# A change to a kernel

A Trainium2 kernel in Tile for eight cores. Each change is traced through the code before it is run; then its result is given, and at the end why.

## The inputs

From the reference program:

~~~python
D_MODEL = 2048
BATCH = 1
SEQ = 512
DEPTH = 1
CHUNK = 64
Q_BLOCK = 128
N_MIXERS = 3
N_HEADS = 4
HEAD_DIM = 256
ATTN_WIDTH = N_HEADS * HEAD_DIM
DIFF_QK_DIM = HEAD_DIM // 2
D_FF = -(-8 * D_MODEL // (3 * 256)) * 256
RMS_EPS = 1e-6
DIFF_EPS = 1e-5
ALIBI_MAX_EXP = 8.0
HI = lax.Precision.HIGHEST
kernel_name = "chunk_causal_hybrid_fox_stickbreak_diffattn"
_drawn_inputs = setup_float32
def setup_float32(seed: int = 0) -> dict:
    key = jax.random.key(0)
    keys = jax.random.split(key, 20)
    D, H, A = D_MODEL, N_HEADS, ATTN_WIDTH
    n_fox = len(range(0, DEPTH, N_MIXERS))
    n_sb = len(range(1, DEPTH, N_MIXERS))
    n_diff = len(range(2, DEPTH, N_MIXERS))
    def nrm(i, shape, scale):
        return jax.random.normal(keys[i], shape, jnp.float32) * scale
    return {
        "x": nrm(0, (BATCH, SEQ, D), 1.0),
        "norm_mix": 1.0 + nrm(1, (DEPTH, D), 0.02),
        "fox_w_in": nrm(2, (n_fox, D, 3 * A + H), D ** -0.5),
        "fox_b_f": 2.0 + nrm(3, (n_fox, H), 0.5),
        "fox_w_out": nrm(4, (n_fox, A, D), A ** -0.5),
        "sb_w_in": nrm(5, (n_sb, D, 3 * A), D ** -0.5),
        "sb_w_out": nrm(6, (n_sb, A, D), A ** -0.5),
        "diff_w_in": nrm(7, (n_diff, D, 3 * A), D ** -0.5),
        "diff_lambda_q1": nrm(8, (n_diff, DIFF_QK_DIM), 0.1),
        "diff_lambda_k1": nrm(9, (n_diff, DIFF_QK_DIM), 0.1),
        "diff_lambda_q2": nrm(10, (n_diff, DIFF_QK_DIM), 0.1),
        "diff_lambda_k2": nrm(11, (n_diff, DIFF_QK_DIM), 0.1),
        "diff_subln": 1.0 + nrm(12, (n_diff, HEAD_DIM), 0.02),
        "diff_w_out": nrm(13, (n_diff, A, D), A ** -0.5),
        "norm_ffn": 1.0 + nrm(14, (DEPTH, D), 0.02),
        "ffn_w_gate_up": nrm(15, (DEPTH, D, 2 * D_FF), D ** -0.5),
        "ffn_w_down": nrm(16, (DEPTH, D_FF, D), D_FF ** -0.5),
        "final_norm": 1.0 + nrm(17, (D,), 0.02),
    }
def setup_float32(seed=0):
    import zlib
    import numpy as np
    out = dict(_drawn_inputs(seed))
    spreads = {}
    factors = {'norm_mix': 4.331, 'norm_ffn': 4.0, 'final_norm': 2.822}
    for name, (base, spread) in spreads.items():
        noise = np.random.default_rng([zlib.crc32(name.encode()), seed]).standard_normal(out[name].shape)
        drawn = base * np.exp(spread * noise) if base else spread * noise
        out[name] = __import__('jax').numpy.asarray(drawn.astype(out[name].dtype))
    for name, factor in factors.items():
        out[name] = (out[name] * factor).astype(out[name].dtype)
    return out
def setup_inputs():
    return {k: jnp.asarray(v).astype(jnp.bfloat16) for k, v in setup_float32(0).items()}
~~~

## The kernel

This version passes the check below.

~~~python
from concourse import bass, mybir
from concourse.replica_groups import get_hbm_peer
BF = mybir.dt.bfloat16
F32 = mybir.dt.float32
F32R = mybir.dt.float32r
I32 = mybir.dt.int32
ACTF = mybir.ActivationFunctionType
ALU = mybir.AluOpType
AX = mybir.AxisListType
ET = mybir.EngineType
POOL = ET.Pool
C8 = ("core_a", "core_b", "hbm")
RG = [list(range(8))]
D, S, A, DFF = 2048, 512, 1024, 5632
FS = DFF // 8
NB, BR = 2, 256
P = 128
NEG = -1.0e30
def input_shard_spec():
    return {
        "x": (None, None, C8),
        "norm_mix": (None, C8),
        "fox_w_out": (None, None, C8),
        "ffn_w_down": (None, None, C8),
        "norm_ffn": (None, C8),
        "final_norm": (C8,),
    }
def kernel(tc, ins, outs):
    nc = tc.nc
    out = outs[0]
    SYNC = mybir.DependencyInfo(mybir.DependencyClass.Sync, mybir.DependencyReason.DATA)
    NOSYNC = mybir.DependencyInfo(mybir.DependencyClass.NoSync, mybir.DependencyReason.DATA)
    with (
        tc.sbuf_pool(name="sb", bufs=1) as sb,
        tc.sbuf_pool(name="wk", bufs=2) as wk,
        tc.psum_pool(name="pm", bufs=2) as pm,
        tc.psum_pool(name="pa", bufs=2) as pa,
        tc.psum_pool(name="pg", bufs=4) as pg,
    ):
        def T(shape, dt, name):
            return sb.tile(shape, dt, name=name)
        def bank(dt=F32, pool=pm, tag="mm", name="ps"):
            return pool.tile([P, 2048 // mybir.dt.size(dt)], dt, name=name, tag=tag)
        def after(inst, *deps):
            for d in deps:
                tc.add_manual_dep(inst.ins, d.ins.name, SYNC, reason="order")
        first = {}
        def mm(o, lhsT, rhs, owner, stop=False):
            f = first.get(id(owner))
            i = nc.tensor.matmul(o, lhsT=lhsT, rhs=rhs, start=f is None, stop=stop, skip_group_check=True)
            first.setdefault(id(owner), (i, owner))
            return i
        def rsqrt(v, n, name):
            h = T([P, n], F32, name + "h")
            u = T([P, n], F32, name + "u")
            nc.vector.tensor_scalar(u[:], v, 1.0 / D, 1e-6, ALU.mult, ALU.add)
            y = T([P, n], F32, name + "y")
            yi = y[:].bitcast(I32)
            nc.vector.tensor_scalar(yi, u[:].bitcast(I32), 1, None, ALU.logical_shift_right)
            nc.vector.tensor_scalar(h[:], u[:], -0.5, None, ALU.mult)
            nc.vector.tensor_scalar(yi, yi, -1.0, float(0x5F3759DF), ALU.mult, ALU.add)
            t = T([P, n], F32, name + "t")
            for _ in range(2):
                if n == 1:
                    nc.vector.scalar_tensor_tensor(out=t[:], in0=y[:], scalar=h[:], in1=y[:], op0=ALU.mult, op1=ALU.mult)
                else:
                    nc.vector.tensor_tensor(out=t[:], in0=y[:], in1=y[:], op=ALU.mult)
                    nc.vector.tensor_tensor(out=t[:], in0=t[:], in1=h[:], op=ALU.mult)
                nc.vector.scalar_tensor_tensor(out=y[:], in0=t[:], scalar=1.5, in1=y[:], op0=ALU.add, op1=ALU.mult)
            return y
        pidv = nc.vector.partition_id()
        par = pidv % 2
        npar = (pidv + 1) % 2
        hd = pidv // 2
        pid = nc.sync.partition_id()
        xs = T([P, 4, 256], BF, "xs")
        xv = ins["x"][0].rearrange("(t p) c -> p t c", p=P)
        gmT = T([P, 2], BF, "gmT")
        gfb = T([P, 2], BF, "gfb")
        bfb = T([P, 4], BF, "bfb")
        nc.scalar.dma_start(out=xs[:, 0:2, :], in_=xv[:, 0:2, :])
        nc.scalar.dma_start(out=gmT[:], in_=ins["norm_mix"][0].rearrange("(k c) -> c k", c=P))
        nc.scalar.dma_start(out=xs[:, 2:4, :], in_=xv[:, 2:4, :])
        nc.scalar.dma_start(out=bfb[:], in_=ins["fox_b_f"][0:1, :].broadcast_to([P, 4]))
        warm = T([P, 512], BF, "warm")
        nc.vector.memset(warm[:], 0.0)
        identb = T([P, P], BF, "identb")
        nc.gpsimd.memset(identb[:], 0.0)
        nc.gpsimd.affine_select(out=identb[:], in_=identb[:], compare_op=ALU.not_equal, fill=1.0, base=0, pattern=[[-1, P]], channel_multiplier=1)
        identr = T([P, P], F32R, "identr")
        nc.vector.tensor_copy(identr[:], identb[:])
        ident16 = T([P, P], F32R, "ident16")
        nc.vector.tensor_scalar(ident16[:], identb[:], -16.0, None, ALU.mult)
        maskl = T([P, 3 * P], BF, "maskl")
        nc.gpsimd.memset(maskl[:], 0.0)
        nc.gpsimd.affine_select(out=maskl[:], in_=maskl[:], compare_op=ALU.is_ge, fill=NEG, base=P, pattern=[[-1, 3 * P]], channel_multiplier=1)
        maskn = maskl[:, P:2 * P]
        onesb = T([P, 1], BF, "onesb")
        nc.vector.memset(onesb[:], 1.0)
        wm = [T([P, 8, 256], BF, "wm0")]
        wm1 = [T([P, 4, 256], BF, f"wm1{r}") for r in range(2)]
        wv = [T([P, 8, P], BF, f"wv{a}") for a in range(2)]
        wf = T([P, 2, 4], BF, "wf")
        wout = T([P, 8, 256], BF, "wout")
        gfin = T([P, 256], BF, "gfin")
        wga = [T([P, 8, 256], BF, f"wga{a}") for a in range(2)]
        wx = [T([P, 8, 768], BF, f"wx{a}") for a in range(2)]
        wub = [T([P, 8, 384], BF, f"wub{a}") for a in range(2)]
        wd = [w[:] for w in (wga[0], wga[1], wout, wm[0])]
        wd5 = wv[0][:].rearrange("p r c -> p (r c)").rearrange("p (j c) -> p j c", j=4)
        def wdown(t, r):
            return wd5[:, r] if t == 5 else wm1[r // 4][:, r % 4] if t == 4 else wd[t][:, r]
        xTs = [[T([P, BR], BF, f"xTs{b}{a}") for a in range(2)] for b in range(NB)]
        xT = [[T([P, 8, BR], BF, f"xT{b}{a}") for a in range(2)] for b in range(NB)]
        s1_s = T([P, 4, 5], F32, "s1_s")
        s1 = T([P, 8, 20], F32, "s1")
        QK = [T([P, 2, 2, BR], F32R, f"QK{b}") for b in range(NB)]
        V = T([P, 4, P], BF, "V")
        Qs = T([P, 2, P], F32R, "Qs")
        VP = T([P, 4, P], BF, "VP")
        OTs = [T([P, BR], BF, f"OTs{b}") for b in range(NB)]
        OT = [T([P, 8, BR], BF, f"OT{b}") for b in range(NB)]
        hs = [[T([P, BR], BF, f"hs{b}{a}") for a in range(2)] for b in range(NB)]
        hT = [T([P, 2, 8, S], BF, "hT")]
        hT = hT[0]
        st_s = [T([P, 2], F32, f"sts{b}") for b in range(NB)]
        st = [T([P, 8, 2], F32, f"st{b}") for b in range(NB)]
        acg = [T([P, 8, S], BF, f"acg{t}") for t in range(5)]
        acp = T([P, BR], BF, "acp")
        ac5 = T([P, 8, BR], BF, "ac5")
        fs_s = [T([P, 1 + i // 3], F32, f"fss{i}") for i in range(4)]
        fs = [T([P, 8, 1 + i // 3], F32, f"fs{i}") for i in range(4)]
        o_g = [xT[i // 2][i % 2][:].rearrange("p a b -> p (a b)").rearrange("p (r c) -> p r c", r=8) for i in range(4)]
        flat = lambda x: [y for z in x for y in (flat(z) if isinstance(z, list) else [z])]
        shared = flat([xT, s1, QK, VP, OT, hT, st, acg, acp, ac5, fs])
        win = ins["fox_w_in"][0].rearrange("(r a p) c -> a p r c", a=2, p=P)
        wgu_v = ins["ffn_w_gate_up"][0].rearrange("(r a p) c -> a p r c", a=2, p=P)
        wd_v = ins["ffn_w_down"][0].rearrange("(r q) c -> q r c", q=FS)
        moff = (pid % 2) * A + (pid // 2) * 256
        def load(o, i, *deps):
            d = nc.sync.dma_start(out=o, in_=i)
            after(d, *deps)
            return d
        with (
            tc.collective(replica_groups=RG, shared_outs=[t[:] for t in shared], sems=40) as cc,
            tc.manual_schedule(),
        ):
            semi = iter(cc.sems)
            lslot, lsrc = next(semi), []
            def gather(dst, src, pat="R p f -> S p R f", group=None, local=False):
                if group is not None:
                    if not group:
                        group.update(sem=next(semi), n=0, dst=[])
                    group["n"] += cc.remote_dma_broadcast_einops(dst, src, remote_sem=group["sem"], repeat=pat)
                    group["dst"].append(dst)
                    return
                sem = next(semi)
                lsem = lslot if local else None
                n = cc.remote_dma_broadcast_einops(dst, src, remote_sem=sem, repeat=pat, local_sem=lsem)
                if local:
                    lsrc.append(src)
                    if len(lsrc) == 4:
                        cc.wait_inc(lsem, 4 * nc.gpsimd.remote_dma_broadcast_local_sem_inc, acquire_for_writing=lsrc)
                cc.wait_inc(sem, n, acquire=[dst])
            def arrive(group):
                cc.wait_inc(group["sem"], group["n"], acquire=group["dst"])
            load(wm[0][:], win[0, :, :, bass.ds(moff, 256)])
            load(wf[:], ins["fox_w_in"][0].rearrange("(r a p) c -> r p a c", a=2, p=P)[bass.ds(pid, 1), :, :, 3 * A:3 * A + 4].rearrange("r p a c -> (r p) a c"))
            pw = bank(name="pw", pool=pg, tag="gu")
            def keep_warm(n, w=512):
                for _ in range(n):
                    nc.tensor.matmul(pw[:, 0:w], lhsT=warm[:, 0:P], rhs=warm[:, 0:w], start=True, stop=True)
            nc.scalar.preload_act_table_set("natural_log_exp_and_others")
            epsb = T([P, 1], F32, "epsb")
            nc.vector.memset(epsb[:], 1e-6)
            ssa = T([P, 2], F32, "ssa")
            gmf = T([P, 2], F32, "gmf")
            nc.vector.tensor_copy(gmf[:], gmT[:])
            ev = [[None] * 2 for _ in range(NB)]
            pxs = [None] * NB
            s1_group = {}
            for b in range(NB):
                px = pxs[b] = [bank(BF, name="px", pool=(pa, pm)[b], tag=("at", "mm")[b]) for _ in range(2)]
                for a in range(2):
                    for i in range(2):
                        nc.tensor.transpose(px[a][:, P * i:P * i + P], xs[:, 2 * b + i, P * a:P * a + P], identb[:])
                keep_warm(4 - 2 * b, 128)
                for a in range(2):
                    ev[b][a] = nc.vector.tensor_scalar(xTs[b][a][:], px[a][:, 0:BR], gmf[:, a:a + 1], None, ALU.mult)
                    if b == 0 and a == 0:
                        for i in range(2):
                            gather(xT[0][0][:, :, P * i:P * i + P], xTs[0][0][:, P * i:P * i + P])
                    elif b == 0:
                        gather(xT[0][a][:], xTs[0][a][:], group=s1_group)
            xsT = [[None, T([P, BR], BF, "xsT01")], [T([P, BR], BF, f"xsT1{a}") for a in range(2)]]
            jk = wk.tile([P, 256], BF, name="jk", tag="jk")
            jv = wk.tile([P, 256], BF, name="jv", tag="jk")
            for i in range(2):
                nc.scalar.activation(out=jk[:], in_=xs[:, i, :], func=ACTF.Square, accum_out=ssa[:, i:i + 1])
                nc.vector.tensor_tensor_reduce(out=jv[:], in0=xs[:, 2 + i, :], in1=xs[:, 2 + i, :], scale=1.0, scalar=0.0, op0=ALU.mult, op1=ALU.add, accum_out=s1_s[:, 2 + i, 4:5])
            nc.vector.tensor_copy(s1_s[:, 0:2, 4], ssa[:])
            for b, a in ((0, 1), (1, 0), (1, 1)):
                nc.scalar.copy(xsT[b][a][:], pxs[b][a][:, 0:BR])
            keep_warm(2)
            keep_warm(1, 128)
            pf = bank(name="pf", pool=pa, tag="at")
            for i in range(4):
                for a in range(2):
                    mm(pf[:, 4 * i:4 * i + 4], xTs[i // 2][a][:, P * (i % 2):P * (i % 2) + P], wf[:, a, :], pf, a == 1)
            sev = nc.vector.tensor_copy(s1_s[:, :, 0:4], pf[:, 0:16].rearrange("p (i c) -> p i c", i=4))
            gather(s1[:], s1_s[:].rearrange("p i c -> p (i c)"), group=s1_group)
            arrive(s1_group)
            for rh in range(2):
                load(wm1[rh][:], win[1, :, 4 * rh:4 * rh + 4, bass.ds(moff, 256)], *([] if rh else [sev]))
            rb = T([P, S], F32, "rb")
            pq = [None, None]
            qev = [None, None]
            def qk_part(b, a, hf, ks=range(8), c=slice(0, BR)):
                if pq[b] is None:
                    pq[b] = [bank(name="pq", pool=pg, tag="gu") for _ in range(2)]
                for k in ks:
                    w = wm[0][:, k] if a == 0 else wm1[k // 4][:, k % 4]
                    mm(pq[b][hf][:, c], w[:, P * hf:P * hf + P], xT[b][a][:, k, c], pq[b][hf], a == 1 and k == 7)
            def qk_half(b, a):
                for hf in range(2):
                    qk_part(b, a, hf)
            def qk_send(b):
                for hf in range(2):
                    qev[b] = nc.vector.tensor_tensor(out=QK[b][:, bass.ds(par, 1), hf, :], in0=pq[b][hf][:, 0:BR].unsqueeze(1), in1=rb[:, BR * b:BR * b + BR].unsqueeze(1), op=ALU.mult)
                sem = next(semi)
                for arm in tc.SwitchCoreId(engines=[POOL], n=128):
                    peer = get_hbm_peer(arm.pa)
                    s = arm.logical % 2
                    cc.remote_dma(QK[b][:, s], QK[b][:, s], remote_sem=sem, pid=peer.peer_pid, routing_id=peer.peer_routing_id, dma_engine_mask=peer.peer_dma_mask)
                cc.wait_inc(sem, 16, acquire=[QK[b][:]])
            pvs = [None, None]
            def v_part(b, a, i):
                if a == 0 and i == 0:
                    pvs[b] = [bank(name="pv") for _ in range(2)]
                for k in range(8):
                    mm(pvs[b][i][:, 0:P], xT[b][a][:, k, P * i:P * i + P], wv[a][:, k, :], pvs[b][i], a == 1 and k == 7)
            def v_half(b, a):
                for i in range(2):
                    v_part(b, a, i)
            def v_rows(b, i):
                o, p, r = V[:, 2 * b + i, :], pvs[b][i][:, 0:P], r1f[:, 2 * b + i:2 * b + i + 1]
                return nc.scalar.activation(out=o, in_=p, func=ACTF.Copy, scale=r)
            def bcast(cols, n, ident=identr):
                pb = bank(name="pb", pool=pa, tag="at")
                for i in range(n):
                    nc.tensor.matmul(pb[:, P * i:P * i + P], lhsT=cols[:, i:i + 1].broadcast_to([P, P]), rhs=ident[:], start=True, stop=True, skip_group_check=True)
                return pb
            for i in range(2):
                for hf in range(2):
                    qk_part(0, 0, hf, c=slice(P * i, P * i + P))
            sr = T([P, 4, 5], F32, "sr")
            sri = nc.vector.tensor_reduce(out=sr[:].rearrange("p i c -> p (i c)"), in_=s1[:].rearrange("p r i -> p i r"), axis=AX.X, op=ALU.add)
            gather(xT[1][0][:], xTs[1][0][:], local=True)
            after(cc.last_trigger, sri)
            for rh in range(2):
                load(wv[0][:, 4 * rh:4 * rh + 4], win[0, :, 4 * rh:4 * rh + 4, bass.ds(2 * A + pid * P, P)], *([] if rh else [sri]))
            r1 = T([P, 4], F32R, "r1")
            lnv = T([P, 4], F32, "lnv")
            nc.scalar.activation(out=lnv[:], in_=sr[:, :, 4], func=ACTF.Ln, bias=epsb[:], scale=1.0 / D)
            nc.scalar.activation(out=r1[:], in_=lnv[:], func=ACTF.Exp, scale=-0.5)
            r1f = r1[:].bitcast(F32)
            pb = bcast(r1, 4)
            bff = T([P, 4], F32, "bff")
            nc.vector.tensor_copy(bff[:], bfb[:])
            bfo = T([P, 1], F32, "bfo")
            nc.vector.tensor_copy(bfo[:], bff[:, bass.ds(hd, 1)])
            z = T([P, 4], F32, "z")
            nc.vector.tensor_tensor(out=z[:].unsqueeze(2), in0=sr[:, :, bass.ds(hd, 1)], in1=r1[:].unsqueeze(2), op=ALU.mult)
            nc.vector.tensor_scalar(z[:], z[:], bfo[:], None, ALU.add)
            na = T([P, 4], F32, "na")
            nc.vector.scalar_tensor_tensor(out=na[:], in0=z[:], scalar=-1.0, in1=z[:], op0=ALU.mult, op1=ALU.min)
            nc.scalar.activation(out=na[:], in_=na[:], func=ACTF.Exp)
            nc.scalar.activation(out=na[:], in_=na[:], func=ACTF.Ln, bias=1.0)
            nc.scalar.preload_act_table_set("exp_and_others")
            nc.vector.tensor_copy(rb[:], pb[:])
            ls = T([P, 4], F32R, "ls")
            nc.vector.scalar_tensor_tensor(out=ls[:], in0=z[:], scalar=0.0, in1=na[:], op0=ALU.min, op1=ALU.subtract)
            Y3 = T([P, S], F32, "Y3")
            Yx = T([P, 3 * P], F32, "Yx")
            Y = [Yx[:, 0:P], Yx[:, P:3 * P]]
            def cum():
                p = bcast(ls, 4, ident16)
                nc.vector.tensor_tensor_scan(Y3[:, 0:BR], warm[:, 0:BR], p[:, 0:BR], 0.0, ALU.add, ALU.add)
                nc.vector.tensor_tensor(out=Y[0], in0=Y3[:, 0:P], in1=maskn, op=ALU.add)
                i = nc.vector.tensor_tensor(out=Y[1], in0=Y3[:, 0:BR], in1=maskl[:, 0:BR], op=ALU.add)
                nc.scalar.copy(lsb[:], p[:, BR:S])
                return i
            lsb = T([P, BR], F32, "lsb")
            def cum_late():
                nc.vector.tensor_tensor_scan(Y3[:, BR:S], warm[:, 0:BR], lsb[:], Y3[:, BR - 1:BR], ALU.add, ALU.add)
                nc.vector.tensor_tensor(out=Y3[:, BR:S], in0=Y3[:, BR:S], in1=maskl[:, bass.ds(npar * P, BR)], op=ALU.add)
            sev0 = []
            def scores(b, i):
                qt = 3 if b else i
                W = P * (qt + 1)
                ps = bank(name="ps", pool=pg, tag="gu")
                for kb in range(b + 1):
                    kw = min(BR, W - BR * kb)
                    for hf in range(2):
                        q = Qs[:, hf, :] if b else QK[b][:, 0, hf, P * i:P * i + P]
                        mm(ps[:, BR * kb:BR * kb + kw], q, QK[kb][:, 1, hf, 0:kw], ps, hf == 1)
                yt = Y3[:] if b else Y[qt]
                sf = wk.tile([P, 512], F32, name="sf", tag="tg")
                m = wk.tile([P, 1], F32, name="m")
                nc.vector.tensor_tensor_reduce(out=sf[:, 0:W], in0=ps[:, 0:W], in1=yt, scale=1.0 / 16, scalar=-3.0e38, op0=ALU.add, op1=ALU.max, accum_out=m[:])
                sev0.append(nc.vector.tensor_scalar(m[:], m[:], -1.0, None, ALU.mult))
                return qt, W, sf, m
            def expo(sc):
                qt, W, sf, m = sc
                pe = wk.tile([P, 512], BF, name="pe", tag="pe")
                l = wk.tile([P, 1], F32, name="l")
                nc.scalar.activation(out=pe[:, 0:W], in_=sf[:, 0:W], func=ACTF.Exp, bias=m[:], accum_out=l[:])
                return qt, W, pe, l
            def normalise(sc):
                qt, W, pe, l = sc
                nc.vector.reciprocal(l[:], l[:])
                nc.vector.tensor_scalar(pe[:, 0:W], pe[:, 0:W], l[:], None, ALU.mult)
            def p_rows(sc):
                qt, W, pe, l = sc
                pp = bank(BF, name="pp", pool=pa, tag="at")
                for kb in range(qt + 1):
                    nc.tensor.transpose(pp[:, P * kb:P * kb + P], pe[:, P * kb:P * kb + P], identb[:])
                pT = wk.tile([P, 4, P], BF, name="pT")
                nc.vector.tensor_copy(pT[:, 0:qt + 1, :].rearrange("p a b -> p (a b)"), pp[:, 0:W])
                return pT
            oev = [None, None]
            def pv_mm(b, pTs):
                po = bank(name="po")
                if b == 0:
                    for i in range(2):
                        for kb in range(i + 1):
                            mm(po[:, P * i:P * i + P], V[:, kb, :], pTs[i][:, kb, :], po, kb == i)
                    oev[b] = nc.scalar.copy(OTs[b][:], po[:, 0:BR])
                else:
                    for i, v in enumerate((V, VP)):
                        for kb in range(4):
                            mm(po[:, P * i:P * i + P], v[:, kb, :], pTs[0][:, kb, :], po, kb == 3)
                    for i, h in enumerate((par, npar)):
                        oev[b] = nc.vector.tensor_copy(OTs[b][:, bass.ds(h * P, P)], po[:, P * i:P * i + P])
                gather(OT[b][:], OTs[b][:], local=b == 0)
            def v_send():
                sem = next(semi)
                for arm in tc.SwitchCoreId(engines=[POOL], n=128):
                    peer = get_hbm_peer(arm.pa)
                    cc.remote_dma(VP[:], V[:], remote_sem=sem, pid=peer.peer_pid, routing_id=peer.peer_routing_id, dma_engine_mask=peer.peer_dma_mask)
                cc.wait_inc(sem, 16, acquire=[VP[:]])
            xhi = [T([P, 2, BR], BF, f"xhi{b}") for b in range(NB)]
            r2c = [None, None]
            r2b = T([P, S], F32, "r2b")
            stv = [None, None]
            hev = [[None] * 2 for _ in range(NB)]
            def outproj(b):
                sq = wk.tile([P, 2, BR], BF, name="sq")
                pys = [bank(name="py", pool=pg, tag="gu") for _ in range(2)]
                for a, py in enumerate(pys):
                    if (b, a) == (0, 0):
                        for i in range(2):
                            mm(py[:, P * i:P * i + P], xs[:, i, P * a:P * a + P], identb[:], py, False)
                    for r in range(8):
                        if b == 0:
                            mm(py[:, 0:BR], wout[:, r, P * a:P * a + P], OT[b][:, r, :], py, r == 7)
                        else:
                            o = OT[b][:].rearrange("p (h s) (f c) -> p h f s c", s=2, f=2)[:, r // 2, r % 2]
                            mm(py[:, 0:BR].rearrange("p (s c) -> p s c", s=2), wout[:, r, P * a:P * a + P], o, py, r == 7)
                    if b or a:
                        xf = wk.tile([P, 512], F32, name="xf", tag="tg")
                        nc.vector.tensor_tensor(out=xf[:, 0:BR], in0=py[:, 0:BR], in1=xsT[b][a][:], op=ALU.add)
                        py = xf
                    hev[b][a] = nc.scalar.activation(out=hs[b][a][:], in_=py[:, 0:BR], func=ACTF.Copy, scale=gff[:, a:a + 1])
                    gather(hT[:, a, :, BR * b:BR * b + BR], hs[b][a][:], local=a == 0 and b == 0)
                    yield
                    nc.scalar.activation(out=sq[:, a, :], in_=py[:, 0:BR], func=ACTF.Square)
                    nc.vector.tensor_copy(xhi[b][:, a, :], py[:, 0:BR])
                    yield sq
            def stats_send(b, sq):
                pst = bank(name="pst", pool=pa, tag="at")
                for i in range(2):
                    for a in range(2):
                        mm(pst[:, i:i + 1], sq[:, a, P * i:P * i + P], onesb[:], pst, a == 1)
                stv[b] = nc.vector.tensor_copy(st_s[b][:], pst[:, 0:2])
                gather(st[b][:], st_s[b][:])
            def stats_recv(b):
                v2 = wk.tile([P, 2], F32, name="v2")
                nc.vector.tensor_reduce(out=v2[:], in_=st[b][:].rearrange("p r i -> p i r"), axis=AX.X, op=ALU.add)
                r2c[b] = rsqrt(v2[:], 2, f"r2{b}")
            def r2bcast(b):
                r2r = wk.tile([P, 2], F32R, name="r2r")
                nc.vector.tensor_copy(r2r[:], r2c[b][:])
                p = bcast(r2r, 2)
                nc.vector.tensor_scalar(r2b[:, BR * b:BR * b + BR], p[:, 0:BR], 0.5, None, ALU.mult)
            for ks in (range(4), range(4, 8)):
                for hf in range(2):
                    qk_part(0, 1, hf, ks)
            qk_send(0)
            for rh in range(2):
                load(wv[1][:, 4 * rh:4 * rh + 4], win[1, :, 4 * rh:4 * rh + 4, bass.ds(2 * A + pid * P, P)], *([] if rh else [qev[0]]))
            qk_part(1, 0, 0)
            bni = cum()
            gather(xT[1][1][:], xTs[1][1][:], local=True)
            after(cc.last_trigger, bni)
            gff = T([P, 2], F32, "gff")
            qk_part(1, 0, 1, range(4))
            v_part(0, 0, 0)
            sc = [expo(scores(0, i)) for i in range(2)]
            v_part(0, 0, 1)
            qk_part(1, 0, 1, range(4, 8))
            v_part(0, 1, 0)
            load(gfb[:], ins["norm_ffn"][0].rearrange("(k c) -> c k", c=P), sev0[0])
            load(wout[:], ins["fox_w_out"][0].rearrange("(k p) c -> p k c", p=P))
            load(wga[0][:, 0:4], wgu_v[0, :, 0:4, bass.ds(pid * FS, 256)])
            for c in sc:
                normalise(c)
            pT0 = [p_rows(sc[0])]
            v_rows(0, 0)
            v_part(0, 1, 1)
            pT0.append(p_rows(sc[1]))
            v_rows(0, 1)
            cum_late()
            qk_part(1, 1, 0, range(4))
            pv_mm(0, pT0)
            qk_part(1, 1, 0, range(4, 8))
            qk_part(1, 1, 1)
            qk_send(1)
            load(wga[0][:, 4:8], wgu_v[0, :, 4:8, bass.ds(pid * FS, 256)], qev[1])
            load(wx[0][:, 0:3, 0:320], wgu_v[0, :, 0:3, bass.ds(pid * FS + DFF, 320)])
            nc.vector.tensor_copy(gff[:], gfb[:])
            v_half(1, 0)
            o0 = outproj(0)
            next(o0)
            nc.vector.tensor_copy(Qs[:], QK[1][:, 0, :, bass.ds(par * P, P)])
            v_half(1, 1)
            for i in range(2):
                vev = v_rows(1, i)
            v_send()
            load(wx[0][:, 3:8, 0:320], wgu_v[0, :, 3:8, bass.ds(pid * FS + DFF, 320)], vev)
            load(wga[1][:, 0:4], wgu_v[1, :, 0:4, bass.ds(pid * FS, 256)])
            sc = scores(1, 0)
            next(o0)
            sc = expo(sc)
            next(o0)
            load(wga[1][:, 4:8], wgu_v[1, :, 4:8, bass.ds(pid * FS, 256)], hev[0][1])
            load(wx[1][:, 0:4, 0:320], wgu_v[1, :, 0:4, bass.ds(pid * FS + DFF, 320)])
            normalise(sc)
            sq0 = next(o0)
            def silu_mul(g, u, n, rows, dst):
                w = rows.stop - rows.start
                tg = wk.tile([P, 512], F32, name="tg", tag="tg")
                ur = wk.tile([P, 512], F32, name="ur", tag="ur", bufs=1)
                th = wk.tile([P, 512], F32, name="th", tag="th", bufs=1)
                nc.vector.tensor_tensor(out=tg[0:n, 0:w], in0=g, in1=r2b[0:n, rows], op=ALU.mult)
                nc.scalar.activation(out=th[0:n, 0:w], in_=tg[0:n, 0:w], func=ACTF.Tanh)
                nc.vector.scalar_tensor_tensor(out=ur[0:n, 0:w], in0=u, scalar=2.0, in1=r2b[0:n, rows], op0=ALU.mult, op1=ALU.mult)
                nc.vector.scalar_tensor_tensor(out=tg[0:n, 0:w], in0=th[0:n, 0:w], scalar=1.0, in1=tg[0:n, 0:w], op0=ALU.add, op1=ALU.mult)
                return nc.vector.tensor_tensor(out=dst, in0=ur[0:n, 0:w], in1=tg[0:n, 0:w], op=ALU.mult)
            acg_group = {}
            aev = {}
            def gate_small(b):
                rows = slice(BR * b, BR * b + BR)
                pgs = [bank(name="pgu", pool=pg, tag="gu") for _ in range(2)]
                for a in range(2):
                    for g, w in enumerate((wga[a], wx[a])):
                        for t, p in enumerate(pgs):
                            for r in range(8):
                                mm(p[:, BR * g:BR * g + BR], w[:, r, P * t:P * t + P], hT[:, a, r, rows], p, a == 1 and r == 7)
                            yield pgs
            def gate_small_out(b, pgs):
                rows = slice(BR * b, BR * b + BR)
                for t, p in enumerate(pgs):
                    acs = wk.tile([P, 512], BF, name="acs", tag="acs", bufs=3)
                    aev[b, t] = silu_mul(p[:, 0:BR], p[:, BR:2 * BR], P, rows, acs[:, 0:BR])
                    gather(acg[t][:, :, rows], acs[:, 0:BR], group=acg_group)
            def gate_big(t):
                o = P * (t - 2)
                ps2 = [bank(name="pgu", pool=pg, tag="gu") for _ in range(2)]
                for g in range(2):
                    for a in range(2):
                        for r in range(8):
                            mm(ps2[g][:], wx[a][:, r, 384 + o:384 + o + P] if g == 0 else wub[a][:, r, o:o + P], hT[:, a, r, :], ps2[g], a == 1 and r == 7)
                acs = wk.tile([P, 512], BF, name="acs", tag="acs", bufs=3)
                aev[t] = silu_mul(ps2[0][:], ps2[1][:], P, slice(0, S), acs[:])
                gather(acg[t][:], acs[:], group=acg_group if t < 4 else None)
            def gate_half():
                p = bank(name="pgu", pool=pg, tag="gu")
                for a in range(2):
                    for r in range(8):
                        mm(p[:], wx[a][:, r, 256:384], hT[:, a, r, :], p, a == 1 and r == 7)
                u = wk.tile([64, S], F32, name="u", bufs=1)
                nc.scalar.copy(u[:], p[64:128, :])
                acs = wk.tile([P, 512], BF, name="acs", tag="acs", bufs=3)
                aev[5] = silu_mul(u[:], p[0:64, :], 64, slice(0, S), acs[0:64, :])
                sem = next(semi)
                for arm in tc.SwitchCoreId(engines=[POOL], n=128):
                    peer = get_hbm_peer(arm.pa)
                    s = arm.logical % 2
                    dst = acp[64 * s:64 * s + 64, :]
                    cc.remote_dma(dst, acs[0:64, BR * (1 - s):BR * (1 - s) + BR], remote_sem=sem, pid=peer.peer_pid, routing_id=peer.peer_routing_id, dma_engine_mask=peer.peer_dma_mask)
                    cc.remote_dma(dst, acs[0:64, BR * s:BR * s + BR], remote_sem=sem, pid=arm.pa.pnc, routing_id=arm.pa.rid, dma_engine_mask=peer.peer_dma_mask)
                cc.wait_inc(sem, 32, acquire=[acp[:]])
                gather(ac5[:], acp[:], group=acg_group)
            q = gate_small(0)
            next(q)
            next(q)
            pT1 = [p_rows(sc)]
            next(q)
            stats_send(0, sq0)
            pv_mm(1, pT1)
            stats_recv(0)
            load(wx[1][:, 4:8, 0:320], wgu_v[1, :, 4:8, bass.ds(pid * FS + DFF, 320)], oev[1])
            for _ in range(3):
                next(q)
            *_, sq1 = outproj(1)
            load(wx[0][:, 0:4, 320:768], wgu_v[0, :, 0:4, bass.ds(pid * FS + 256, 448)])
            next(q)
            p0 = next(q)
            r2bcast(0)
            stats_send(1, sq1)
            load(wx[0][:, 4:8, 320:768], wgu_v[0, :, 4:8, bass.ds(pid * FS + 256, 448)], hev[1][1])
            for rh in range(2):
                load(wx[1][:, 4 * rh:4 * rh + 4, 320:768], wgu_v[1, :, 4 * rh:4 * rh + 4, bass.ds(pid * FS + 256, 448)], *([stv[1]] if rh == 0 else []))
            for a in range(2):
                for rh in range(2):
                    load(wub[a][:, 4 * rh:4 * rh + 4, :], wgu_v[a, :, 4 * rh:4 * rh + 4, bass.ds(pid * FS + DFF + 320, 384)])
            load(gfin[:], ins["final_norm"][:].unsqueeze(0).broadcast_to([P, 256]))
            gate_small_out(0, p0)
            stats_recv(1)
            for p1 in gate_small(1):
                pass
            r2bcast(1)
            gate_small_out(1, p1)
            for t in (0, 1, 2, 5, 3, 4):
                src = wd_v[P * t + (64 if t > 1 else 0):][0:P] if t < 5 else None
                if t < 4:
                    load(wd[t], src, aev[1, 1])
                elif t == 4:
                    for rh in range(2):
                        load(wm1[rh][:], src[:, 4 * rh:4 * rh + 4], aev[1, 1])
                else:
                    for s in range(2):
                        load(wd5[64 * s:64 * s + 64], ins["ffn_w_down"][0].rearrange("(j s q) c -> s q j c", s=2, q=FS)[s, 256:320], aev[1, 1])
            gate_big(2)
            gate_half()
            gate_big(3)
            arrive(acg_group)
            gate_big(4)
            nc.scalar.preload_act_table_set("abs_reciprocal_sqrt_and_small")
            def finish(rt, pieces, hold=None):
                o2 = o_g[rt].rearrange("p r c -> p (r c)")
                v3 = wk.tile([P, 1], F32, name="v3")
                nc.vector.tensor_reduce(out=v3[:], in_=fs[rt][:], axis=AX.XY, op=ALU.add)
                r3 = T([P, 1], F32, f"r3{rt}")
                nc.scalar.activation(out=r3[:], in_=v3[:], func=ACTF.Abs_reciprocal_sqrt, bias=epsb[:], scale=1.0 / D)
                c0 = 0
                for w, eng in pieces:
                    nc.vector.tensor_scalar(o2[:, c0:c0 + w], o2[:, c0:c0 + w], r3[:], None, ALU.mult)
                    if eng is not None:
                        eng.dma_start(out=out[0, P * rt:P * rt + P, c0:c0 + w], in_=o2[:, c0:c0 + w])
                    c0 += w
            class Rows:
                def __init__(self, rt, c0, w):
                    self.rt, self.c0, self.w = rt, c0, w
                    self.pd = bank(name="pd", pool=pg, tag="gu")
                    for c in range(c0, c0 + w, 64):
                        o = c % P
                        mm(self.pd[:, c - c0:c - c0 + 64], xhi[rt // 2][:, c // P, P * (rt % 2):P * (rt % 2) + P], identb[:, o:o + 64], self.pd, False)
                def part(self, ts):
                    rt, c0, w, o = self.rt, self.c0, self.w, self.pd[:, 0:self.w]
                    for t in ts:
                        if t < 5:
                            for r in range(8):
                                mm(o, acg[t][:, r, P * rt:P * rt + P], wdown(t, r)[:, c0:c0 + w], self.pd, t == 4 and r == 7)
                        else:
                            for j in range(4):
                                mm(o, ac5[:, 2 * j + rt // 2, P * (rt % 2):P * (rt % 2) + P], wdown(5, j)[:, c0:c0 + w], self.pd, False)
                def send(self, n, last):
                    rt, c0, w = self.rt, self.c0, self.w
                    jk2 = wk.tile([P, 256], BF, name="jk2", tag="jk")
                    o_s = wk.tile([P, 256], BF, name="o_s")
                    def square():
                        nc.scalar.activation(out=jk2[:, 0:w], in_=self.pd[:, 0:w], func=ACTF.Square, accum_out=fs_s[rt][:, n:n + 1])
                    if last:
                        square()
                    oi = nc.vector.tensor_tensor(out=o_s[:, 0:w], in0=self.pd[:, 0:w], in1=gfin[:, c0:c0 + w], op=ALU.mult)
                    if not last:
                        square()
                    if last:
                        gather(fs[rt][:], fs_s[rt][:])
                    gather(o_g[rt][:, :, c0:c0 + w], o_s[:, 0:w], group=ogroup if rt == 3 else None)
                    return oi
            sp, act = nc.sync, nc.scalar
            ogroup = {}
            rows = [Rows(rt, 0, 256) for rt in range(2)]
            for x in rows:
                x.part((0, 1, 2, 5, 3))
            for x in rows:
                x.part((4,))
                x.send(0, True)
            rows = Rows(2, 0, 256)
            rows.part((0, 1, 2, 5, 3, 4))
            for rt in range(2):
                finish(rt, ((1024, sp), (1024, sp)))
            rows.send(0, True)
            rows = Rows(3, 0, 192)
            rows.part((0, 1, 2, 5, 3, 4))
            finish(2, ((1024, sp), (1024, None)))
            rows.send(0, False)
            rows = Rows(3, 192, 64)
            rows.part((0, 1, 2, 5, 3, 4))
            oi = rows.send(1, True)
            arrive(ogroup)
            late = sp.dma_start(out=out[0, 2 * P:3 * P, 1024:2048], in_=o_g[2].rearrange("p r c -> p (r c)")[:, 1024:2048])
            after(late, oi)
            finish(3, ((256, act), (512, sp), (640, act), (640, sp)))
~~~

## The check

Each version is built for the chip and then run in the instruction-level simulator with its race detector on. The run must end, and the outputs must be finite and agree with the reference within bounds. A version can fail by a data race, a semaphore race, a deadlock, NaN or inf, wrong values, a read of memory that it has not written, or a refusal by the build. The simulator fills memory that was never written with NaN and refuses most reads of bytes that still belong to an earlier tile. Tile gives a tile its slot at its first write; tiles of one tag take their slots in the order in which the code first writes them, while other ready work may be reordered; a deadlock over slots is found when the kernel is built. The race detector takes semaphore waits and drains, with what follows from them, as order. Queue order serves between TensorE's matmuls and transposes, except in the row-tile case below; on another engine it does not order a compute instruction's write after an earlier compute instruction's read, whatever the distance. It also counts as data races, when nothing orders them, two engines on one PSUM bank and 32-partition quadrant, reads included; two matmuls from different row tiles of one tiling mode into one bank and quadrant; and two Pool instructions in which different Q7 cores both read or both write the same 16 partitions, the cores being counted from each operand's start partition. A wait on an engine's compute instruction covers its earlier compute instructions. Most reads of SBUF or PSUM bytes last written under another tensor's name are refused, padding included.

## Change 1, to the kernel above

~~~diff
--- before.py
+++ after.py
@@ -146,22 +146,21 @@
             tc.manual_schedule(),
         ):
             semi = iter(cc.sems)
-            lslot, lsrc = next(semi), []
-            def gather(dst, src, pat="R p f -> S p R f", group=None, local=False):
-                if group is not None:
-                    if not group:
-                        group.update(sem=next(semi), n=0, dst=[])
-                    group["n"] += cc.remote_dma_broadcast_einops(dst, src, remote_sem=group["sem"], repeat=pat)
-                    group["dst"].append(dst)
+            lsem, lsrc, linc = next(semi), [], [0]
+            def sent(src, n):
+                lsrc.append(src)
+                linc[0] += n
+            def gather(dst, src, pat="R p f -> S p R f", group=None):
+                sem = next(semi) if not group else group["sem"]
+                n = cc.remote_dma_broadcast_einops(dst, src, remote_sem=sem, repeat=pat, local_sem=lsem)
+                sent(src, nc.gpsimd.remote_dma_broadcast_local_sem_inc)
+                if group is None:
+                    cc.wait_inc(sem, n, acquire=[dst])
                     return
-                sem = next(semi)
-                lsem = lslot if local else None
-                n = cc.remote_dma_broadcast_einops(dst, src, remote_sem=sem, repeat=pat, local_sem=lsem)
-                if local:
-                    lsrc.append(src)
-                    if len(lsrc) == 4:
-                        cc.wait_inc(lsem, 4 * nc.gpsimd.remote_dma_broadcast_local_sem_inc, acquire_for_writing=lsrc)
-                cc.wait_inc(sem, n, acquire=[dst])
+                if not group:
+                    group.update(sem=sem, n=0, dst=[])
+                group["n"] += n
+                group["dst"].append(dst)
             def arrive(group):
                 cc.wait_inc(group["sem"], group["n"], acquire=group["dst"])
             load(wm[0][:], win[0, :, :, bass.ds(moff, 256)])
@@ -231,7 +230,8 @@
                 for arm in tc.SwitchCoreId(engines=[POOL], n=128):
                     peer = get_hbm_peer(arm.pa)
                     s = arm.logical % 2
-                    cc.remote_dma(QK[b][:, s], QK[b][:, s], remote_sem=sem, pid=peer.peer_pid, routing_id=peer.peer_routing_id, dma_engine_mask=peer.peer_dma_mask)
+                    cc.remote_dma(QK[b][:, s], QK[b][:, s], remote_sem=sem, local_sem=lsem, pid=peer.peer_pid, routing_id=peer.peer_routing_id, dma_engine_mask=peer.peer_dma_mask)
+                sent(QK[b][:], 16)
                 cc.wait_inc(sem, 16, acquire=[QK[b][:]])
             pvs = [None, None]
             def v_part(b, a, i):
@@ -255,7 +255,7 @@
                     qk_part(0, 0, hf, c=slice(P * i, P * i + P))
             sr = T([P, 4, 5], F32, "sr")
             sri = nc.vector.tensor_reduce(out=sr[:].rearrange("p i c -> p (i c)"), in_=s1[:].rearrange("p r i -> p i r"), axis=AX.X, op=ALU.add)
-            gather(xT[1][0][:], xTs[1][0][:], local=True)
+            gather(xT[1][0][:], xTs[1][0][:])
             after(cc.last_trigger, sri)
             for rh in range(2):
                 load(wv[0][:, 4 * rh:4 * rh + 4], win[0, :, 4 * rh:4 * rh + 4, bass.ds(2 * A + pid * P, P)], *([] if rh else [sri]))
@@ -342,12 +342,13 @@
                             mm(po[:, P * i:P * i + P], v[:, kb, :], pTs[0][:, kb, :], po, kb == 3)
                     for i, h in enumerate((par, npar)):
                         oev[b] = nc.vector.tensor_copy(OTs[b][:, bass.ds(h * P, P)], po[:, P * i:P * i + P])
-                gather(OT[b][:], OTs[b][:], local=b == 0)
+                gather(OT[b][:], OTs[b][:])
             def v_send():
                 sem = next(semi)
                 for arm in tc.SwitchCoreId(engines=[POOL], n=128):
                     peer = get_hbm_peer(arm.pa)
-                    cc.remote_dma(VP[:], V[:], remote_sem=sem, pid=peer.peer_pid, routing_id=peer.peer_routing_id, dma_engine_mask=peer.peer_dma_mask)
+                    cc.remote_dma(VP[:], V[:], remote_sem=sem, local_sem=lsem, pid=peer.peer_pid, routing_id=peer.peer_routing_id, dma_engine_mask=peer.peer_dma_mask)
+                sent(V[:], 16)
                 cc.wait_inc(sem, 16, acquire=[VP[:]])
             xhi = [T([P, 2, BR], BF, f"xhi{b}") for b in range(NB)]
             r2c = [None, None]
@@ -372,7 +373,7 @@
                         nc.vector.tensor_tensor(out=xf[:, 0:BR], in0=py[:, 0:BR], in1=xsT[b][a][:], op=ALU.add)
                         py = xf
                     hev[b][a] = nc.scalar.activation(out=hs[b][a][:], in_=py[:, 0:BR], func=ACTF.Copy, scale=gff[:, a:a + 1])
-                    gather(hT[:, a, :, BR * b:BR * b + BR], hs[b][a][:], local=a == 0 and b == 0)
+                    gather(hT[:, a, :, BR * b:BR * b + BR], hs[b][a][:])
                     yield
                     nc.scalar.activation(out=sq[:, a, :], in_=py[:, 0:BR], func=ACTF.Square)
                     nc.vector.tensor_copy(xhi[b][:, a, :], py[:, 0:BR])
@@ -401,7 +402,7 @@
                 load(wv[1][:, 4 * rh:4 * rh + 4], win[1, :, 4 * rh:4 * rh + 4, bass.ds(2 * A + pid * P, P)], *([] if rh else [qev[0]]))
             qk_part(1, 0, 0)
             bni = cum()
-            gather(xT[1][1][:], xTs[1][1][:], local=True)
+            gather(xT[1][1][:], xTs[1][1][:])
             after(cc.last_trigger, bni)
             gff = T([P, 2], F32, "gff")
             qk_part(1, 0, 1, range(4))
@@ -471,7 +472,7 @@
             def gate_small_out(b, pgs):
                 rows = slice(BR * b, BR * b + BR)
                 for t, p in enumerate(pgs):
-                    acs = wk.tile([P, 512], BF, name="acs", tag="acs", bufs=3)
+                    acs = wk.tile([P, BR], BF, name="acm", tag="acm", bufs=4)
                     aev[b, t] = silu_mul(p[:, 0:BR], p[:, BR:2 * BR], P, rows, acs[:, 0:BR])
                     gather(acg[t][:, :, rows], acs[:, 0:BR], group=acg_group)
             def gate_big(t):
@@ -481,7 +482,7 @@
                     for a in range(2):
                         for r in range(8):
                             mm(ps2[g][:], wx[a][:, r, 384 + o:384 + o + P] if g == 0 else wub[a][:, r, o:o + P], hT[:, a, r, :], ps2[g], a == 1 and r == 7)
-                acs = wk.tile([P, 512], BF, name="acs", tag="acs", bufs=3)
+                acs = wk.tile([P, 512], BF, name="acs", tag="acs", bufs=4)
                 aev[t] = silu_mul(ps2[0][:], ps2[1][:], P, slice(0, S), acs[:])
                 gather(acg[t][:], acs[:], group=acg_group if t < 4 else None)
             def gate_half():
@@ -491,15 +492,16 @@
                         mm(p[:], wx[a][:, r, 256:384], hT[:, a, r, :], p, a == 1 and r == 7)
                 u = wk.tile([64, S], F32, name="u", bufs=1)
                 nc.scalar.copy(u[:], p[64:128, :])
-                acs = wk.tile([P, 512], BF, name="acs", tag="acs", bufs=3)
+                acs = wk.tile([P, 512], BF, name="acs", tag="acs", bufs=4)
                 aev[5] = silu_mul(u[:], p[0:64, :], 64, slice(0, S), acs[0:64, :])
                 sem = next(semi)
                 for arm in tc.SwitchCoreId(engines=[POOL], n=128):
                     peer = get_hbm_peer(arm.pa)
                     s = arm.logical % 2
                     dst = acp[64 * s:64 * s + 64, :]
-                    cc.remote_dma(dst, acs[0:64, BR * (1 - s):BR * (1 - s) + BR], remote_sem=sem, pid=peer.peer_pid, routing_id=peer.peer_routing_id, dma_engine_mask=peer.peer_dma_mask)
-                    cc.remote_dma(dst, acs[0:64, BR * s:BR * s + BR], remote_sem=sem, pid=arm.pa.pnc, routing_id=arm.pa.rid, dma_engine_mask=peer.peer_dma_mask)
+                    cc.remote_dma(dst, acs[0:64, BR * (1 - s):BR * (1 - s) + BR], remote_sem=sem, local_sem=lsem, pid=peer.peer_pid, routing_id=peer.peer_routing_id, dma_engine_mask=peer.peer_dma_mask)
+                    cc.remote_dma(dst, acs[0:64, BR * s:BR * s + BR], remote_sem=sem, local_sem=lsem, pid=arm.pa.pnc, routing_id=arm.pa.rid, dma_engine_mask=peer.peer_dma_mask)
+                sent(acs[0:64, :], 32)
                 cc.wait_inc(sem, 32, acquire=[acp[:]])
                 gather(ac5[:], acp[:], group=acg_group)
             q = gate_small(0)
@@ -579,7 +581,7 @@
                 def send(self, n, last):
                     rt, c0, w = self.rt, self.c0, self.w
                     jk2 = wk.tile([P, 256], BF, name="jk2", tag="jk")
-                    o_s = wk.tile([P, 256], BF, name="o_s")
+                    o_s = wk.tile([P, 256], BF, name="o_s", bufs=5)
                     def square():
                         nc.scalar.activation(out=jk2[:, 0:w], in_=self.pd[:, 0:w], func=ACTF.Square, accum_out=fs_s[rt][:, n:n + 1])
                     if last:
@@ -612,6 +614,7 @@
             rows.part((0, 1, 2, 5, 3, 4))
             oi = rows.send(1, True)
             arrive(ogroup)
+            cc.wait_inc(lsem, linc[0], acquire_for_writing=lsrc)
             late = sp.dma_start(out=out[0, 2 * P:3 * P, 1024:2048], in_=o_g[2].rearrange("p r c -> p (r c)")[:, 1024:2048])
             after(late, oi)
             finish(3, ((256, act), (512, sp), (640, act), (640, sp)))
~~~

### Trace

1. The diff, hunk by hunk.
 - `gather`: the `local` flag goes. `lsem` is put on every broadcast, `sent` records source and increment, and the early wait at four sources is gone. The group branch is rewritten.
 - `qk_send`: adds `local_sem=lsem` and `sent(QK[b][:], 16)`.
 - The xT[1][0], OT, hT and xT[1][1] gathers lose `local`.
 - `v_send`: adds the local semaphore and `sent(V[:], 16)`.
 - `gate_small_out`: takes a new tag `acm`, [P,256] BF, bufs=4.
 - `gate_big`, `gate_half`: tag `acs` goes from 3 to 4 bufs; `gate_half` adds two local increments and `sent(..., 32)`.
 - `Rows.send`: `o_s` goes from 2 to 5 bufs.
 - The tail gets one wait on `lsem` for `linc[0]` with `acquire_for_writing=lsrc`.

2. `gather` semaphore choice. `sem = next(semi) if not group else group["sem"]`. With `group=None` a fresh semaphore is taken. With an empty dict it is also fresh, then `group.update(sem=sem, n=0, dst=[])` stores it and `group["n"] += n` starts from 0. On the second call the dict is truthy and the same semaphore returns. For s1_group: xT[0][1] takes one semaphore, s1 adds to it, and `arrive` waits for the sum with both destinations. `gate_big(4)` passes None and waits at once, as before. The number of semaphores drawn equals the old one, since `lsem` replaces `lslot`. Is a remote count changed? No: `n` is returned by the same call and is used as before.

3. Can the local wait be met by a different set of increments, or never be met? Broadcasts: xT[0][0] halves 2, xT[0][1] 1, s1 1, xT[1][0] and xT[1][1] 2, OT 2, hT 4, st 2, small acg 4, big acg 3 (t=2,3,4), ac5 1, fs 4, o_g 5. That makes 31. Each adds `remote_dma_broadcast_local_sem_inc`, the constant that the old code multiplied by 4 for four broadcasts. Point sends: QK twice 16, V 16, `gate_half` 2×16 = 32, so 80. The loops over `SwitchCoreId` arms issue in one arm per core, while `sent` stands outside the loop and counts once. The remote side confirms the scale: one `remote_dma` is awaited as 16, two as 32. The total is 31·inc + 80, and the wait demands exactly that. No `gather` or `remote_dma` follows it (`finish(3)` only scales and stores), so no increment can arrive unordered after the wait. There is only one wait, so no partial value is used. The Trainium skill on DMA warns that several DMAs sharing one semaphore make intermediate values ambiguous; here only the full total is used, so the warning does not bite.

4. Can the wait hang? It stands on the collective's engine after `arrive(ogroup)`. Local completions need only this core's own issued sends, all of which precede it. No send waits for it, and peers receive all data without it. No cycle.

5. Removed early wait. It stood after the hT(0,0) send and released xTs[1][0], xTs[1][1], OTs[0] and hs[0][0] for writing. Does anyone rewrite these afterwards? xTs[b][a] is written only by `ev[b][a]`; OTs[0] only by the copy in `pv_mm(0)`; hs[0][0] only by its activation. They are `T` tiles with distinct names and one buffer each. So no write lost its guard. Did the wait also order remote writes into xT, reused as `o_g`? Each core's xT[1][0] and xT[1][1] arrival is still waited through its own remote semaphore, before that core's QK and V matmuls and so before its later sends. A peer's o_g write follows the acg arrivals from every core, which follow those matmuls. That chain does not use `lsem`.

6. Sources now in flight until the end: is any slot reused?
 - `acm`: two per `gate_small_out`, called for b=0 and b=1: slots 0,1 then 2,3. Four tiles, four slots.
 - `acs`: gate_big(2) slot 0, gate_half slot 1, gate_big(3) slot 2, gate_big(4) slot 3. Four of four.
 - `o_s`: rt 0, 1, 2, then rt 3 with w=192 and w=64: five tiles, five slots.
 No slot wait can need the final wait, so no slot deadlock at build and no overwrite of an in-flight source. Both writers of tag `acs` agree on bufs=4.

7. Other sources: fs_s[3] has columns 0 and 1 written by the two `square` calls before its single gather. s1_s columns 0:4 and 4 are written before its gather. V is written by `v_rows` for all four rows before `v_send`, and afterwards is only read. acp is written only by the two remote copies awaited at 32. In `gate_half` the two sends read columns 0:256 and 256:512 of rows 0:64, and the recorded source covers both.

8. QK: `remote_dma(QK[b][:, s], QK[b][:, s])` followed by `wait_inc(sem, 16, acquire=[QK[b][:]])`. Could the acquisition clash with the own slot still being read? Core s receives the peer's slot 1−s; the physical write touches the other half. The acquire names the same bytes as before, and later accesses (`Qs`, the matmuls) are reads. Whether the builder objects to an acquire over a source with a pending local semaphore is not printed; the printed accesses contain no overlapping write.

9. Space. Growth: acs 3072 becomes 4096, acm adds 2048, o_s 1024 becomes 2560: +4608 bytes per partition. The total needs bytes, with padding to 32.
 - Inputs and constants (xs, small loads, warm, identities, maskl, onesb): 5248.
 - Weights: wm0, wm1, wv 12288; wf, wout, gfin 4640; wga, wx, wub 45056. Running 67232.
 - xTs, xT 18432; s1_s, s1 736; QK 8192; V, Qs, VP, OTs 4096; OT, hs, hT 26624; st 192. Running 125504.
 - acg 40960; acp, ac5 4608; fs 288. Running 171360.
 - Later `T` tiles: epsb, ssa, gmf 96; xsT, rb 3584; sr and seven small 320; Y3, Yx, lsb, xhi, r2b 8704; gff, rsqrt, r3 416. Running 184480.
 - wk without acs/o_s: jk and jv 2048, tg 4096, pe, pT, sq 6144, ur, th, u 6144, m, l, v2, r2r, v3 320: 18752. Running 203232.
 - acs, acm, o_s: 8704. Total 211936.
 The Trainium skill's SBUF size table gives 224−16, about 208 KiB, on trn2. About 900 bytes remain: it fits, narrowly.

10. Operands: `acs[:, 0:BR]` on the [P,256] `acm` tile is the full tile; the gather reads the same 256 columns just written by `silu_mul`. No shape runs out, no read precedes a write, and values are untouched.

11. Weighing. No arithmetic changes. The riskiest new access is the long-lived reading of source tiles under one shared semaphore. It is closed by `acm` 4/4, `acs` 4/4, `o_s` 5/5 and by the tail wait for `linc[0]` after the last send. Remaining doubts are the margin of about 900 bytes and builder bookkeeping for the QK acquire. The forecast is a pass.

Verdict before the run: it passes the check (chance of passing: 77 in 100).

### Result

The version passed the check.

## Why change 1 passed

A near version deadlocked:

~~~text
concourse.bass_interp.DeadlockException: Deadlock detected!
Tile acs_1681 (needed by I-1689, InstTensorTensor from kernel.py::460) is waiting for a slot of tag 'acs' (without tag= or offset=, a tile's tag is its name) of pool 'wk' (bufs=7); all of that tag's slots are held by acs_1135, acs_1145, acs_1243, acs_1253, acs_1305, acs_1334, acs_1636.
If the tiles on a line above must be live at the same time, raise bufs= for their tag or give some of them another tag.
Core 0, ins I-1690, InstRemoteDMABroadcastHostgenTriggerAnt from kernel.py::155 deadlocked waiting for instruction I-1689, InstTensorTensor from kernel.py::460 to complete in instruction I-1690
[cut]
~~~

From that version to this one:

~~~diff
--- before.py
+++ after.py
@@ -473,5 +473,5 @@
                 rows = slice(BR * b, BR * b + BR)
                 for t, p in enumerate(pgs):
-                    acs = wk.tile([P, 512], BF, name="acs", tag="acs", bufs=7)
+                    acs = wk.tile([P, BR], BF, name="acm", tag="acm", bufs=4)
                     aev[b, t] = silu_mul(p[:, 0:BR], p[:, BR:2 * BR], P, rows, acs[:, 0:BR])
                     gather(acg[t][:, :, rows], acs[:, 0:BR], group=acg_group)
@@ -483,5 +483,5 @@
                         for r in range(8):
                             mm(ps2[g][:], wx[a][:, r, 384 + o:384 + o + P] if g == 0 else wub[a][:, r, o:o + P], hT[:, a, r, :], ps2[g], a == 1 and r == 7)
-                acs = wk.tile([P, 512], BF, name="acs", tag="acs", bufs=7)
+                acs = wk.tile([P, 512], BF, name="acs", tag="acs", bufs=4)
                 aev[t] = silu_mul(ps2[0][:], ps2[1][:], P, slice(0, S), acs[:])
                 gather(acg[t][:], acs[:], group=acg_group if t < 4 else None)
@@ -493,5 +493,5 @@
                 u = wk.tile([64, S], F32, name="u", bufs=1)
                 nc.scalar.copy(u[:], p[64:128, :])
-                acs = wk.tile([P, 512], BF, name="acs", tag="acs", bufs=7)
+                acs = wk.tile([P, 512], BF, name="acs", tag="acs", bufs=4)
                 aev[5] = silu_mul(u[:], p[0:64, :], 64, slice(0, S), acs[0:64, :])
                 sem = next(semi)
~~~

The easiest place to break was slot reuse. `gather` now puts `lsem` on every broadcast, and the only count declared on `lsem` is `cc.wait_inc(lsem, linc[0], acquire_for_writing=lsrc)`, after the last send. By default such a declaration executes nothing and holds no engine. Later writes of the listed sources wait, for a total that includes those last sends. A source slot taken again before the tail would therefore need sends that come after it.

The source tiles number eight: two from each of two `gate_small_out` calls, then `gate_big(2)`, `gate_half`, `gate_big(3)` and `gate_big(4)`. The near version had all eight on tag `acs` with `bufs=7`. Its message lists seven holders and acs_1681 waiting, needed by I-1689, with the broadcast trigger I-1690 waiting behind it. Tiles of one tag are first written in code order, so the eighth, waiting tile is the one of `gate_big(4)`.

This version splits the tag: `tag="acm", bufs=4` serves the four small tiles and `tag="acs", bufs=4` the other four. `bufs=5` covers the five `o_s` tiles. No source slot is reused.

The removed early wait guarded only `xTs[1][0]`, `xTs[1][1]`, `OTs[0]` and `hs[0][0]`, which no later line writes. The pass settles nothing about the chip.

The trace in hindsight. Step 6 decided it: four `acm`, four `acs` and five `o_s` tiles against 4, 4 and 5 slots. The near run fits that count, since eight tiles on seven slots deadlocked.

Step 4 is false in "It stands on the collective's engine after `arrive(ogroup)`". Here `cc.wait_inc` without `block_collective=True` executes nothing and holds no engine; later writes of the sources wait.

Recounted and right: 31 broadcasts plus 80 in step 3, and 211936 bytes with about 900 left in step 9. The result settles the two doubts of step 11, the space margin and the acquire over `QK`. Step 8 left that acquire to builder behaviour not printed.

To carry over. When one declared local count after the last send releases all send sources, count the source tiles of each tag against its `bufs`: one tile more than slots waits for sends that come after it.
